# A change to a kernel

A Trainium2 kernel in raw Bass. Each change is traced through the code before it is run; then its result is given, and at the end why.

## The inputs

From the reference program:

~~~python
D_MODEL = 1024
BATCH = 1
SEQ = 256
DEPTH = 1
HEAD_DIM = 64
SCALE = HEAD_DIM ** -0.5
NEG_INF = -1e30
EPS = 1e-6
A_GROUPS = ((128, 1), (512, 4), (2048, 16))
A_HEADS_PER_GROUP = 4
A_HEADS = A_HEADS_PER_GROUP * len(A_GROUPS)
A_WIDTH = A_HEADS * HEAD_DIM
A_OUT = A_HEADS_PER_GROUP * HEAD_DIM
A_BLOCK = max(w // d for w, d in A_GROUPS)
LRU_WIDTH = D_MODEL // 2
LRU_BLOCKS = 8
LRU_BLOCK_DIM = LRU_WIDTH // LRU_BLOCKS
CONV_WIDTH = 4
LRU_C = 8.0
C_HEADS = 8
C_WIDTH = C_HEADS * HEAD_DIM
MOBA_BLOCK = 256
MOBA_TOPK = 3
MOBA_Q_CHUNK = 32
REL_BUCKETS = 32
REL_MAX_DIST = 2048
REL_HEADS = A_HEADS + C_HEADS
FFN_HIDDEN = -(-8 * D_MODEL // (3 * 256)) * 256
IN_SIZES = (A_WIDTH, A_WIDTH, A_WIDTH, LRU_WIDTH, LRU_WIDTH, C_WIDTH, C_WIDTH, C_WIDTH, 3 * D_MODEL)
IN_COLS = sum(IN_SIZES)
DEPTH_2 = 2
ROPE_THETA = 10000.0
Q_BLOCK = 128
A_HEADS_2 = 8
A_KV_HEADS = 2
A_WINDOW = 128
B_HEADS = 4
IDX_HEADS = 4
IDX_DIM = 64
IDX_TOPK_MAX = 256
C_HEADS_2 = 4
C_NOPE = 64
def setup_inputs(seed=0):
    out = dict(first_inputs(seed))
    for name, value in second_inputs(seed + 1).items():
        if name != "x":
            out[name + "_2"] = value
    return out
def setup_inputs(seed=0):
    import zlib
    import numpy as np
    out = dict(_drawn_inputs(seed))
    spreads = {}
    factors = {'lru_ba': 8.0,
     'lru_bx': 6.514,
     'attn_sinks_2': 5.63,
     'c_q_norm_g_2': 4.216,
     'c_kv_norm_g_2': 8.0}
    for name, (base, spread) in spreads.items():
        noise = np.random.default_rng([zlib.crc32(name.encode()), seed]).standard_normal(out[name].shape)
        drawn = base * np.exp(spread * noise) if base else spread * noise
        out[name] = jnp.asarray(drawn.astype(out[name].dtype))
    for name, factor in factors.items():
        out[name] = (out[name] * factor).astype(out[name].dtype)
    return out
~~~

## The kernel

This version passes the check below. Parts that the changes do not touch are left out, as marked.

~~~python
import math
from contextlib import ExitStack
import numpy as np
import concourse.bass as bass
from concourse import mybir
F32 = mybir.dt.float32
F32R = mybir.dt.float32r
ALU = mybir.AluOpType
ACT = mybir.ActivationFunctionType
AX = mybir.AxisListType
P = 128
S = 256
TT = S // P
D = 1024
KD = D // P
NEG = -1e30
SEL = -3e38
HD = 64
# ... lines 19 to 27 left out
SCALE = HD ** -0.5
# ... lines 29 to 39 left out
TW = 2048
COL_TILES = [0, 3, 6, 1, 4, 7, 2, 5, 8] + list(range(9, 31))
N_COL = len(COL_TILES)
G_LATE = 28
T_PA, T_PB, T_PC, T_WO = 31, 32, 34, 36
T_FFN = 40
FFN_E = FFN // 256
T_L = T_FFN + 3 * FFN_E
L_TILES = 66
# ... lines 49 to 73 left out
        for part in range(parts_of(kind, e)):
# ... lines 75 to 85 left out
def moe_tile(l, kind, e, part=0):
# ... lines 87 to 94 left out
    count = 0
# ... lines 96 to 100 left out
    before = [m for m in range(n) if raw_slot(m) == raw_slot(n)]
    return before[-1] + 1 if before else 0
L_COLS = [4, 5, 6, 7, 0, 1, 2, 3]
L_WIDTHS = [min(256, IN2 - tile * 256) for tile in L_COLS]
J_COL = [0, 1, 2, 3, 4, 5, 7, 9]
# ... lines 106 to 119 left out
C_ID, C_MC, C_MA, C_CC, C_SS, C_CC16, C_SS16, C_TRI, C_G8 = 0, 128, 384, 640, 768, 896, 960, 1024, 1040
# ... lines 121 to 161 left out
def rows_of(ap, n=P):
    return bass.AP(ap.tensor, ap.offset, [[0, n]] + [list(x) for x in ap.ap])
class Chain:
    def __init__(self, eng, sem, base=0, per=0, turn=0):
        self.eng, self.sem, self.base, self.per, self.turn, self.n = eng, sem, base, per, turn, 0
    def __call__(self, ins, apart=None):
# ... lines 168 to 175 left out
def build(nc, I, out):
    with ExitStack() as ctx:
# ... lines 178 to 181 left out
        ps = ctx.enter_context(nc.psum_tensor("ps", [P, 8, 512], F32))
# ... lines 183 to 185 left out
        whi = sb("whi", [P, 3, TW], F32R)
        wlo = sb("wlo", [P, 3, TW], F32R)
        act_hi = sb("act_hi", [P, KD, S], F32R)
        act_lo = sb("act_lo", [P, KD, S], F32R)
# ... lines 190 to 195 stand in the diff
        pt = sb("pt", [P, 768])
# ... lines 197 to 202 left out
        def carve(at, *shape):
            n = int(np.prod(shape))
            assert at + n <= arena_w
            v = arena[:, at:at + n]
            if len(shape) == 2:
                return v.rearrange("p (a b) -> p a b", a=shape[0])
            if len(shape) == 3:
                return v.rearrange("p (a b c) -> p a b c", a=shape[0], b=shape[1])
            return v
        R1, R2, R3 = 0, 30 * 256, 50 * 256
# ... lines 213 to 219 left out
        qc = carve(R2 + 2048, 4, S)
        kc = carve(R2 + 3072, 4, S)
        vc = carve(R2 + 4096, TT, C_HEADS * HD)
# ... lines 223 to 229 stand in the diff
        gb = carve(R3 + 1040, LC, S)
# ... lines 231 to 248 left out
        o1 = o0 + 3072
        cn = carve(o1, TT, C_QR + C_KVR)
        q_c = carve(o1 + 768, TT, 384)
        kv_c = carve(o1 + 1536, TT, 512)
        kcat = carve(o1 + 2560, TT, 4, 96)
# ... lines 254 to 259 stand in the diff
        o2 = o1 + 7424
# ... lines 261 to 280 left out
        one_g = carve(m1 + 336, TT, 4)
        gates_t = carve(m1 + 344, TT, N_EXP)
        g4 = carve(m1 + 376, TT, 4)
        key = carve(m1 + 384, 4)
# ... lines 285 to 296 left out
        xt_hi, xt_lo = (x[:, 0:8, :].rearrange("p a b -> p (a b)").rearrange("p (t d) -> p t d", t=TT) for x in (mix_hi, mix_lo))
# ... lines 298 to 303 left out
        f_t = carve(R1 + 512, 512)
# ... lines 305 to 313 left out
        rstd = tiny(2)
# ... lines 315 to 336 left out
        g_col = sb("g_col", [P, 3 * KD])
# ... lines 338 to 343 left out
        hi_made, lo_made, tile_used = sem("hi_made"), sem("lo_made"), sem("tile_used")
        ring_free = sem("ring_free")
# ... lines 346 to 348 left out
        tr_full, tr_hi, tr_lo = sem("tr_full"), sem("tr_hi"), sem("tr_lo")
        var_ready, rstd_ready = sem("var_ready"), sem("rstd_ready")
        x_in, c_in, init_in, prm_in, lru_in, gln_in = ([sem("x_in0"), sem("x_in1")], sem("c_in"), sem("init_in"), sem("prm_in"),
                                                       sem("lru_in"), sem("gln_in"))
        g_in = sem("g_in")
        gmix_in, gmix_full, gmix_col, sq_sum, warm_rows, diag_set = (sem("gmix_in"), sem("gmix_full"), sem("gmix_col"), sem("sq_sum"),
                                                                     sem("warm_rows"), sem("diag_set"))
        k_full, k_hi, k_lo, x_added, gcol2 = sem("k_full"), sem("k_hi"), sem("k_lo"), sem("x_added"), sem("gcol2")
# ... lines 357 to 360 left out
        sc_full, l_ready, p_ready, pt_full, pt_ready, pv_full, o_ready = (
            sem("sc_full"), sem("l_ready"), sem("p_ready"), sem("pt_full"), sem("pt_ready"), sem("pv_full"), sem("o_ready"))
# ... lines 363 to 369 left out
        g_full, u_full, silu_done, t_ready, hid_h, hid_l = (
            sem("g_full"), sem("u_full"), sem("silu_done"), sem("t_ready"), sem("hid_h"), sem("hid_l"))
# ... lines 372 to 377 left out
        rt_full, rt_exp, sc_turned, one_ready, counted, ord_ready, put_ready = (
            sem("rt_full"), sem("rt_exp"), sem("sc_turned"), sem("one_ready"), sem("counted"), sem("ord_ready"), sem("put_ready"))
        xt_h, xt_l, xg_full, xg_h, xg_l = sem("xt_h"), sem("xt_l"), sem("xg_full"), sem("xg_h"), sem("xg_l")
# ... lines 381 to 391 left out
        def apart(eng, semaphore, value):
# ... lines 393 to 395 left out
            with eng.register() as awaited:
# ... lines 397 to 402 stand in the diff
                heads = [g * A_PER + i for g in range(A_GROUPS)]
# ... lines 404 to 462 left out
        def _(sp):
            def load(c, v, n, src):
# ... lines 465 to 473 left out
                sp.dma_start(d, src).then_inc(raw_in[raw_slot(c + 3 * v) if isinstance(v, int) else c % 3], 16)
            w_in = I["w_in"][0].rearrange("(k p) c -> p k c", p=P)
            for t in range(TT):
                sp.dma_start(x_tok[:, t, :], I["x"][0, t * P:(t + 1) * P, :]).then_inc(x_in[t], 16)
            for n, tile in enumerate(COL_TILES):
                load(n, 0, TW, w_in[:, :, tile * 256:(tile + 1) * 256])
            load(T_PA, 0, TW, I["p_a"][0].rearrange("(k p) c -> p k c", p=P))
            for j in range(2):
# ... lines 482 to 489 stand in the diff
            w_dn = I["w_down"][0].rearrange("(a k p) c -> a p k c", k=2, p=P)
# ... lines 491 to 503 left out
            def load_gate_up(n, row, k0, kk):
# ... lines 505 to 507 left out
                for i, w in enumerate(w_gate_up):
                    d = raw_of(n)[:, i * kk * 256:(i + 1) * kk * 256].rearrange("p (k c) -> p k c", k=kk)
                    sp.dma_start(d, w[row][:, k0:k0 + kk, :]).then_inc(raw_in[raw_slot(n)], 16)
            for l in range(LAYERS):
                t0 = T_L + l * L_TILES
                for n, tile in enumerate(L_COLS):
# ... lines 514 to 517 left out
                    if n == 6:
                        load(t0 + J_UKV, 0, 512, I["w_ukv_2"][l])
                for j in range(4):
# ... lines 521 to 526 stand in the diff
                sp.dma_start(ln_g, rows_of(I["ln2_g_2"][l])).then_inc(gln_in, 16)
                sp.dma_start(ln_b, rows_of(I["ln2_b_2"][l])).then_inc(gln_in, 16)
                sp.wait_ge(ord_ready, l + 1)
                first = {}
# ... lines 531 to 535 left out
                def gate_up(e, half):
                    kind = "AB"[half]
                    kk = 4 // parts_of(kind, e)
# ... lines 539 to 543 left out
                        load(moe_tile(l, "D", e, part), 0, 2 * c, w_d[row(e)][:, :, part * c:(part + 1) * c])
# ... lines 545 to 672 left out
        def _(pe):
            link = Chain(pe, pe_seq)
            def tile_ready(c, v=0):
                pe.wait_ge(lo_made, v * 3 + (c + 1))
            def three(o, ah, al, bh, bl, first, last):
                pe.matmul(o, ah, bh, start=first, stop=False)
                pe.matmul(o, ah, bl, start=False, stop=False)
                return pe.matmul(o, al, bh, start=False, stop=last)
            def cols_tile(c, v, bank, n, rows, parts=(0, 1)):
                tile_ready(c, v)
                s = c % 3
                wh = whi[:, s, 0:KD * n].rearrange("p (k c) -> p k c", k=KD)
                wl = wlo[:, s, 0:KD * n].rearrange("p (k c) -> p k c", k=KD)
                for part in parts:
                    m = slice(part * P, (part + 1) * P)
                    for k in range(KD):
                        f, g = k == 0, k == KD - 1
                        if rows:
                            o = ps[:, bank, part * 256:part * 256 + n]
                            last = three(o, act_hi[:, k, m], act_lo[:, k, m], wh[:, k, :], wl[:, k, :], f, g)
                        else:
                            o = ps[:, bank, part * 256:(part + 1) * 256]
                            last = three(o, wh[:, k, m], wl[:, k, m], act_hi[:, k, :], act_lo[:, k, :], f, g)
                if parts[-1] == 1:
                    last.then_inc(tile_used, 1)
            def down_tile(c, v, hi, lo, first, last):
                tile_ready(c, v)
                s = c % 3
                wh = whi[:, s, :].rearrange("p (k c) -> p k c", k=2)
                wl = wlo[:, s, :].rearrange("p (k c) -> p k c", k=2)
                for t in range(TT):
                    for half in range(2):
                        for k in range(2):
                            m, n = slice(t * P, (t + 1) * P), slice(half * 512, half * 512 + 512)
                            o = ps[:, 4 + 2 * t + half, :]
                            f, g = first and k == 0, last and k == 1
                            a, b, cc, d = hi[:, k, m], lo[:, k, m], wh[:, k, n], wl[:, k, n]
                            pe.matmul(o, a, cc, start=f, stop=False)
                            pe.matmul(o, a, d, start=False, stop=False)
                            x = pe.matmul(o, b, cc, start=False, stop=g)
                        if last and not (t and half):
                            x.then_inc(early_out, 1)
                x.then_inc(tile_used, 1)
            def turn(src, t, before):
                for half in range(2):
                    pe.wait_ge(tok_ready, before + 2 * t + half + 1)
                    for i in range(4):
                        k = 4 * half + i
                        x = pe.transpose(ps[:, 2 * t + half, i * P:(i + 1) * P], src[:, t, k * P:(k + 1) * P], ident)
                    x.then_inc(tr_full, 1)
# ... lines 723 to 740 left out
            def keep_warm(bank, n, rows=idle_rows):
                for _ in range(n):
                    pe.matmul(ps[:, bank, :].rearrange("p (a b) -> p a b", a=2), rows[:, 0, 0:P], rows, start=True, stop=True)
# ... lines 744 to 754 left out
            def values(u, n):
                pe.wait_ge(pt_ready, n + 1)
                if not (isinstance(n, int) and n < 2):
                    pe.wait_ge(o_ready, n - 1)
                o, kts = pv_at(u), u["w"] // P
                for i in range(u["n"]):
                    for kt in range(kts):
# ... lines 762 to 764 left out
                        else:
# ... lines 766 to 776 stand in the diff
                    o = ps[:, 4 + k // 2, (k % 2) * S + t * P:(k % 2) * S + (t + 1) * P]
# ... lines 778 to 788 stand in the diff
                wl = wlo[:, c % 3, :].rearrange("p (k c) -> p k c", k=KD)
                m = slice(0, P)
                o = ps[:, 0, 0:256]
                pe.wait_ge(hi_made, c + 1)
                for k in range(KD):
                    if k % 2 == 0:
                        pe.wait_ge(k_hi, pairs + k // 2 + 1)
# ... lines 796 to 804 left out
            for s in range(N_COL):
# ... lines 806 to 851 left out
                if s == 28:
                    pe.wait_ge(o_ready, 14)
                    pe.wait_ge(pt_ready, 14)
                    for q in range(6):
                        src = o_a[:, :, q * P:(q + 1) * P] if q < 2 else o_c[:, :, (q - 2) * P:(q - 1) * P]
                        for t in range(TT):
# ... lines 858 to 877 stand in the diff
            pe.wait_ge(p_read, 1)
            project(T_PC, (0, 1), 4, 6)
            project(T_PC + 1, (2, 3), 4, 6)
            pe.wait_ge(p_read, 3)
            for j in range(4):
# ... lines 883 to 891 stand in the diff
                    if first:
# ... lines 893 to 896 left out
                    if not first:
                        pe.wait_ge(t_ready, e)
# ... lines 899 to 905 stand in the diff
                with pe.Fori(2, count) as e:
                    gate_up(c0 - 1, v0 + e, e)
                    down(c0 + 1, v0 + e, e, False, False)
                down(c0 + 3 * count - 1, v0, count, False, True)
            experts(T_FFN, 0, FFN_E)
# ... lines 911 to 943 stand in the diff
                    x.then_inc(tb_full, 1)
                def tb_wait(b):
                    pe.wait_ge(tb_free, l * 9 + b)
                def pairs(c0, n):
                    return [h[:, t, c0 + i * P:c0 + (i + 1) * P] for i in range(n) for t in range(TT)]
                def doubled(which):
                    return [twice[which][:, t, :] for t in range(TT)]
# ... lines 951 to 957 stand in the diff
                    tile_ready(T_L + J_UQ, v)
                    s = (T_L + J_UQ) % 3
                    wh = whi[:, s, 0:768].rearrange("p (k c) -> p k c", k=2)
                    wl = wlo[:, s, 0:768].rearrange("p (k c) -> p k c", k=2)
# ... lines 962 to 965 left out
                    x.then_inc(tile_used, 1)
                def up_keys():
                    tile_ready(T_L + J_UKV, v)
                    s = (T_L + J_UKV) % 3
                    for t in range(TT):
# ... lines 971 to 977 stand in the diff
                turns(pairs(IQ, 2) + doubled(0))
# ... lines 979 to 1092 left out
                for half in range(2):
                    pe.wait_ge(tr_hi, l * 12 + 7 + half)
                    route(1, half, (0, 1))
                    pe.wait_ge(tr_lo, l * 12 + 7 + half)
                    x = route(1, half, (2,))
                x.then_inc(tile_used, 1)
                pe.wait_ge(rt_exp, l + 1)
                for t in range(TT):
                    x = pe.transpose(ps[:, 5, t * 16:(t + 1) * 16], gt_sb[:, t * P:(t + 1) * P], ident[0:16, 0:16])
                x.then_inc(sc_turned, 1)
# ... lines 1103 to 1116 stand in the diff
                        for q in range(3):
# ... lines 1118 to 1126 left out
                def half_hidden(kind, p):
                    e = MOE_SEQ[p]
                    parts = parts_of(kind, e)
                    kk = 4 // parts
                    xs_hi, xs_lo = (act_hi, act_lo) if wide(e) else (xg_hi, xg_lo)
                    for part in range(parts):
                        n = moe_tile(l, kind, e, part)
                        tile_ready(n)
                        wh = whi[:, n % 3, 0:TW // parts].rearrange("p (two k c) -> p two k c", two=2, k=kk)
                        wl = wlo[:, n % 3, 0:TW // parts].rearrange("p (two k c) -> p two k c", two=2, k=kk)
# ... lines 1137 to 1172 left out
                        n = moe_tile(l, "D", e, part)
# ... lines 1174 to 1198 left out
                    n = moe_tile(l, "D", MOE_SEQ[N_EXP - 1])
# ... lines 1200 to 1236 left out
                tile_ready(moe_tile(l, "D", MOE_SEQ[N_EXP - 1]))
# ... lines 1238 to 1246 left out
        def _(act):
# ... lines 1248 to 1290 left out
            for k in range(KD):
                act.wait_ge(k_full, k // 2 + 1)
                x = act.activation(act_hi[:, k, :], ps[:, 4 + k // 2, (k % 2) * S:(k % 2 + 1) * S], ACT.Copy, scale=g_col[:, k:k + 1])
                if k % 2:
                    x.then_inc(k_hi, 1)
            def sum_squares(nth):
                for t in range(TT):
                    for half in range(2):
# ... lines 1299 to 1309 stand in the diff
            def evac(s):
                act.wait_ge(tile_used, s + 1)
                ct = COL_TILES[s]
                src = ps[:, s % 2, :].rearrange("p (a b) -> p a b", a=2)
                if ct < 3:
                    dst = qa[:, 2 * ct:2 * ct + 2, :]
                elif ct < 6:
                    dst = ka[:, 2 * (ct - 3):2 * (ct - 3) + 2, :]
                elif ct < 9:
                    dst = va[:, :, (ct - 6) * 256:(ct - 5) * 256]
                elif ct < 11:
# ... lines 1321 to 1323 left out
                    dst = xbp[:, 2 * (ct - 9):2 * (ct - 9) + 2, 3:3 + S]
                elif ct < 13:
                    dst = gb[:, 2 * (ct - 11):2 * (ct - 11) + 2, :]
                elif ct < 15:
                    dst = qc[:, 2 * (ct - 13):2 * (ct - 13) + 2, :]
# ... lines 1329 to 1410 left out
            def experts(c0, v0, count):
                def silu(e, c, v):
                    act.wait_ge(tile_used, v * 3 + (c + 1))
# ... lines 1414 to 1424 stand in the diff
                hidden(0, None, 0)
                split_hi(c0 + 4, v0)
# ... lines 1427 to 1429 left out
                def body(e, last):
# ... lines 1431 to 1434 left out
                    if not last:
                        split_hi(c0 + 3, v0 + e)
                with act.Fori(2, count - 1) as e:
# ... lines 1438 to 1444 stand in the diff
                if l == 0:
# ... lines 1446 to 1452 stand in the diff
                act.dma_start(sinks, rows_of(I["attn_sinks_2"][l])).then_inc(lay_in, 16)
                act.dma_start(c_g[:, 0:C_QR], rows_of(I["c_q_norm_g_2"][l])).then_inc(lay_in, 16)
                act.dma_start(c_g[:, C_QR:C_QR + C_KVR], rows_of(I["c_kv_norm_g_2"][l])).then_inc(lay_in, 16)
                act.dma_start(rbias, rows_of(I["router_bias_2"])).then_inc(lay_in, 16)
                def evac_h(n):
                    act.wait_ge(tile_used, l * L_TILES + (T_L + J_COL[n] + 1))
                    c0, src = L_COLS[n] * 256, ps[:, (N_COL + n) % 2, :].rearrange("p (a b) -> p a b", a=2)
                    if c0 < AK:
                        dst = h[:, :, 0:512].rearrange("p t (j b d) -> p t j b d", b=2, d=HD)[:, :, :, c0 // 256, :]
                        src = src.rearrange("p a (j d) -> p a j d", d=HD)
                    else:
                        dst, src = h[:, :, c0:c0 + L_WIDTHS[n]], src[:, :, 0:L_WIDTHS[n]]
# ... lines 1465 to 1558 left out
                def hidden(p):
                    act.wait_ge(m_turned, l * 16 + p + 1)
                    n = 2 if wide(MOE_SEQ[p]) else 1
                    act.activation(hs_hi[:, 0:n, :, :].rearrange("p s c q -> p (s c q)"), ps[:, 2, 0:n * 256], ACT.Copy)\
                        .then_inc(m_hi2, 1)
# ... lines 1564 to 1567 left out
                    act.wait_ge(tile_used, moe_used(l, "D", e))
# ... lines 1569 to 1599 left out
        def _(dve):
            link = Chain(dve, dve_seq)
            def split_lo(c, v=0, n=TW):
                dve.wait_ge(hi_made, v * 3 + (c + 1))
                dve.tensor_tensor(wlo[:, c % 3, 0:n], raw_of(c, v)[:, 0:n], whi[:, c % 3, 0:n].bitcast(F32), ALU.subtract)\
                    .then_inc(lo_made, 1)
# ... lines 1606 to 1618 left out
            def half_of(half):
                return slice(half * 512, half * 512 + 512)
# ... lines 1621 to 1625 left out
                lk(dve.scalar_tensor_tensor(out=p, in0=scores_at(u), scalar=u["scale"], in1=u["bias"], op0=ALU.mult, op1=ALU.add))
# ... lines 1627 to 1636 left out
            def outs(u, n, lk):
# ... lines 1638 to 1645 left out
                r = spread(rden[:, slot, 0:m], 2, HD)
# ... lines 1647 to 1654 stand in the diff
            dve.wait_ge(gmix_full, 1)
            dve.tensor_copy(g_col[:, 0:KD], ps[:, 2, 0:KD]).then_inc(gmix_col, 1)
            dve.wait_ge(c_in, 16)
            for t in range(TT):
                dve.wait_ge(rstd_ready, t + 1)
                dve.tensor_scalar(diag[:, t, :], ident, rstd[:, t:t + 1], None, ALU.mult).then_inc(diag_set, 1)
            split_lo(0)
            dve.wait_ge(gmix_col, 1)
            for k in range(KD):
                dve.wait_ge(k_hi, k // 2 + 1)
# ... lines 1665 to 1774 left out
            def add_and_factor(used, nth):
# ... lines 1776 to 1779 left out
                def mean_square(t):
                    dve.wait_ge(sq_sum, 4 * nth - 2 + 2 * t + 2)
                    link(dve.tensor_tensor(var[:, t:t + 1], squares[:, 2 * t:2 * t + 1], squares[:, 2 * t + 1:2 * t + 2], ALU.add))
                    dve.tensor_scalar(var[:, t:t + 1], var[:, t:t + 1], 1.0 / D, EPS_RMS, ALU.mult, ALU.add).then_inc(var_ready, 1)
                def diagonal(t):
                    dve.wait_ge(rstd_ready, 2 * nth + t + 1)
                    dve.tensor_scalar(diag2[:, t, :], ident, rstd[:, t:t + 1], None, ALU.mult).then_inc(diag_set, 1)
# ... lines 1787 to 1790 left out
                add(1, 1)
# ... lines 1792 to 1801 stand in the diff
                        x.then_inc(k_lo, 1)
# ... lines 1803 to 1805 left out
            def experts(c0, v0, count):
                def product(e, c, v):
                    dve.wait_ge(tile_used, v * 3 + (c + 1))
                    if not (isinstance(e, int) and e == 0):
                        dve.wait_ge(hid_l, e)
                    up = ps[:, 1, :].rearrange("p (a b) -> p a b", a=2)
                    t3 = f_t.rearrange("p (a b) -> p a b", a=2)
# ... lines 1813 to 1822 stand in the diff
                hidden(0)
                split_lo(c0 + 4, v0)
# ... lines 1825 to 1827 left out
                def body(e, last):
# ... lines 1829 to 1832 left out
                    if not last:
                        split_lo(c0 + 3, v0 + e)
                with dve.Fori(2, count - 1) as e:
# ... lines 1836 to 1848 stand in the diff
                def split(j):
                    split_lo(T_L + j, v, L_SIZES.get(j, TW))
                def norm_stats(q, c0, n):
                    for t in range(TT):
# ... lines 1853 to 1860 left out
                        else:
# ... lines 1862 to 1872 stand in the diff
                split(5)
                dve.wait_ge(ring_free, l * 8 + (N_COL + 4))
# ... lines 1875 to 1921 left out
                def mix_turned(half):
                    for t in range(TT):
                        dve.wait_ge(tr_hi, (l * 3) * 4 + (2 * half + t + 1))
                        m = mix_lo[:, 4 * half:4 * half + 4, t * P:(t + 1) * P]
                        dve.tensor_tensor(m, ps[:, MIX_BANK[half][t], :].rearrange("p (k c) -> p k c", k=4),
                                          mix_hi[:, 4 * half:4 * half + 4, t * P:(t + 1) * P].bitcast(F32), ALU.subtract).then_inc(tr_lo, 1)
                nu = l * U_PER + U_L0
                for i in range(U_PER + 3):
# ... lines 1930 to 1935 left out
                    if i == U_PER + 1:
# ... lines 1937 to 1945 stand in the diff
                        dve.scalar_tensor_tensor(out=x_tok[:, t, c], in0=x_tok[:, t, c], scalar=rstd[:, t:t + 1], in1=ln_b[:, c],
                                                 op0=ALU.mult, op1=ALU.add).then_inc(tok_ready, 2 // parts)
# ... lines 1948 to 1953 left out
                for t in range(TT):
# ... lines 1955 to 1968 left out
                    dve.wait_ge(rstd_ready, l * 4 + 7 + t)
# ... lines 1970 to 1978 stand in the diff
                lk(dve.reciprocal(sc, sc))
# ... lines 1980 to 1999 left out
                lk(dve.tensor_tensor(gsum, gsum, cntg, ALU.max))
# ... lines 2001 to 2008 stand in the diff
                                            op0=ALU.mult, op1=ALU.add))
# ... lines 2010 to 2015 stand in the diff
                lk(dve.tensor_reduce(pos, place, AX.X, ALU.add))
# ... lines 2017 to 2048 left out
                def hidden(p):
                    dve.wait_ge(m_hi2, l * 16 + p + 1)
                    n = 2 if wide(MOE_SEQ[p]) else 1
                    w = lambda x: x[:, 0:n, :, :].rearrange("p s c q -> p (s c q)")
                    dve.tensor_tensor(w(hs_lo), ps[:, 2, 0:n * 256], w(hs_hi).bitcast(F32), ALU.subtract).then_inc(m_lo2, 1)
# ... lines 2054 to 2064 left out
                            dve.wait_ge(tile_used, moe_used(l, "D", MOE_SEQ[p]))
# ... lines 2066 to 2096 left out
                def add_out(t, half):
                    if t and half:
                        dve.wait_ge(tile_used, moe_used(l, "D", MOE_SEQ[N_EXP - 1]))
# ... lines 2100 to 2104 left out
                    add_out(0, half)
                spread_of(lk, 0, EPS_LN, False)
# ... lines 2107 to 2124 stand in the diff
        "p_b", "p_c", "w_out", "g_ffn", "w_gu", "w_down", "g_final", "w_in_2", "attn_sinks_2", "c_q_norm_g_2",
        "c_kv_norm_g_2", "w_uq_2", "w_ukv_2", "w_out_2", "ln1_g_2", "ln1_b_2", "w_router_2", "router_bias_2",
# ... lines 2127 to 2142 left out
~~~

## The check

Each version is built for the chip and then run in the instruction-level simulator with its race detector on. The run must end, and the outputs must be finite and agree with the reference within bounds. A version can fail by a data race, a semaphore race, a deadlock, NaN or inf, wrong values, a read of memory that it has not written, or a refusal by the build. The simulator fills memory that was never written with NaN and refuses most reads of bytes that still belong to an earlier tile. The race detector takes semaphore waits and drains, with what follows from them, as order. Queue order serves between TensorE's matmuls and transposes, except in the row-tile case below; on another engine it does not order a compute instruction's write after an earlier compute instruction's read, whatever the distance. It also counts as data races, when nothing orders them, two engines on one PSUM bank and 32-partition quadrant, reads included; two matmuls from different row tiles of one tiling mode into one bank and quadrant; and two Pool instructions in which different Q7 cores both read or both write the same 16 partitions, the cores being counted from each operand's start partition. A wait on an engine's compute instruction covers its earlier compute instructions. Most reads of SBUF or PSUM bytes last written under another tensor's name are refused, padding included.

## Change 1, to the kernel above

~~~diff
--- before.py
+++ after.py
@@ -190,6 +190,7 @@
         mix_hi = sb("mix_hi", [P, 10, S], F32R)
         mix_lo = sb("mix_lo", [P, 10, S], F32R)
         hid_hi, hid_lo = mix_hi[:, 8:10, :], mix_lo[:, 8:10, :]
+        hid2_hi, hid2_lo = mix_hi[:, 0:2, :], mix_lo[:, 0:2, :]
         x_tok = sb("x_tok", [P, TT, D])
         cst = sb("cst", [P, C_ALL])
         pbuf = sb("pbuf", [P, 2, 768])
@@ -223,7 +224,6 @@
         merged = carve(R2, KD, S)
         diag2 = carve(R2 + 2048, TT, P)
         squared = [carve(at, 512) for at in (R2 + 2304, R2 + 2816, R2 + 3328, R1 + 1536)]
-        g_fin = carve(R2 + 4096, D)
         LP = S + 4
         xbp = carve(R3, LC, LP)
         lru_th = gelu_t
@@ -254,6 +254,7 @@
         qc_t = carve(o1 + 3328, 4, S)
         twice = [carve(o1 + 3328, TT, P), carve(o1 + 10240, TT, P)]
         kc_t = carve(o1 + 4352, 4, S)
+        g_fin = carve(o1, D)
         ln_g = carve(o1 + 3328, D)
         ln_b = carve(o1 + 4352, D)
         mix_tok = carve(o1 + 5376, TT, D)
@@ -397,6 +398,10 @@
                 eng.reg_mov(awaited, value)
                 eng.wait_ge(c_in, 16)
                 eng.wait_ge(semaphore, awaited)
+        def turned_at(k, m, apart):
+            if apart and m.start:
+                return ps[:, 6 + k // 4, (k % 4) * P:(k % 4 + 1) * P]
+            return ps[:, 2 + k // 2, (k % 2) * S + m.start:(k % 2) * S + m.stop]
         def unit_first(u):
             if u < 8:
                 i, t = u // 2, 1 - u % 2
@@ -482,8 +487,6 @@
                 load(T_PB + j, 0, TW, I["p_b"][0].rearrange("(k p) c -> p k c", p=P)[:, :, j * 512:(j + 1) * 512])
             for j in range(2):
                 load(T_PC + j, 0, TW, I["p_c"][0].rearrange("(k p) c -> p k c", p=P)[:, :, j * 512:(j + 1) * 512])
-            sp.wait_ge(o_ready, 14)
-            sp.dma_start(g_fin, rows_of(I["g_final"])).then_inc(g_in, 16)
             for j in range(4):
                 load(T_WO + j, 0, TW, I["w_out"][0].rearrange("(a k p) c -> a p k c", k=2, p=P)[j])
             w_gu = I["w_gu"][0].rearrange("(k p) c -> p k c", p=P)
@@ -521,6 +524,8 @@
                     load(t0 + J_WO + j, 0, TW, w_o2[l * 4 + j])
                 load(t0 + J_RT, 0, 128, w_rt)
                 sp.wait_ge(o_ready, l * U_PER + (U_L0 + U_PER))
+                if l == 0:
+                    sp.dma_start(g_fin, rows_of(I["g_final"])).then_inc(g_in, 16)
                 sp.dma_start(ln_g, rows_of(I["ln1_g_2"][l])).then_inc(gln_in, 16)
                 sp.dma_start(ln_b, rows_of(I["ln1_b_2"][l])).then_inc(gln_in, 16)
                 sp.wait_ge(tok_ready, l * 8 + 4)
@@ -766,11 +771,12 @@
                             oo, f, g = o[:, i * HD:(i + 1) * HD], kt == 0, kt == kts - 1
                         x = pe.matmul(oo, pt[:, b * P:(b + 1) * P], u["v"][i][kt], start=f, stop=g)
                 x.then_inc(pv_full, 1)
+            pe.wait_ge(warm_rows, 1)
+            keep_warm(3, 12)
             pe.wait_ge(c_in, 16)
             pe.wait_ge(gmix_in, 16)
             pe.transpose(ps[:, 2, 0:KD], g_rows, ident[0:KD, 0:KD]).then_inc(gmix_full, 1)
-            pe.wait_ge(warm_rows, 1)
-            keep_warm(3, 5)
+            keep_warm(3, 6)
             for t in range(TT):
                 pe.wait_ge(diag_set, t + 1)
                 for k in range(KD):
@@ -778,11 +784,11 @@
                     x = pe.matmul(o, x_tok[:, t, k * P:(k + 1) * P], diag[:, t, :], start=True, stop=True)
                     if t == TT - 1 and k % 2:
                         x.then_inc(k_full, 1)
-            def turn_scaled(t, signal):
+            def turn_scaled(t, apart, signal):
                 for k in range(KD):
-                    o = ps[:, 2 + k // 2, (k % 2) * S + t * P:(k % 2) * S + (t + 1) * P]
+                    o = turned_at(k, slice(t * P, (t + 1) * P), apart)
                     x = pe.matmul(o, x_tok[:, t, k * P:(k + 1) * P], diag2[:, t, :], start=True, stop=True)
-                    if signal and k % 2:
+                    if signal and k % (4 if apart and t else 2) == (3 if apart and t else 1):
                         x.then_inc(k_full, 1)
             def first_tile(c, pairs):
                 wh = whi[:, c % 3, :].rearrange("p (k c) -> p k c", k=KD)
@@ -858,20 +864,23 @@
                             b = 2 * q + t
                             x = pe.transpose(ps[:, (2, 3, 6)[b // 4], (b % 4) * P:(b % 4 + 1) * P], src[:, t, :], ident)
                     x.then_inc(ot_full, 1)
-            def project(c, banks_, kk, k0):
+            def project(c, banks_, kk, k0, last_bank=None):
                 tile_ready(c)
                 w = TW // kk
                 wh = whi[:, c % 3, :].rearrange("p (k c) -> p k c", k=kk)
                 wl = wlo[:, c % 3, :].rearrange("p (k c) -> p k c", k=kk)
-                for ct in range(w // P):
+                order = range(w // P) if last_bank is None else list(range(2, w // P)) + [0, 1]
+                for ct in order:
+                    if last_bank is not None and ct == 0:
+                        pe.wait_ge(ring_free, last_bank)
                     o = ps[:, banks_[ct // 2], (ct % 2) * 256:(ct % 2) * 256 + 256]
                     m = slice(ct * P, (ct + 1) * P)
                     for k in range(kk):
                         x = three(o, wh[:, k, m], wl[:, k, m], mix_hi[:, k0 + k, :], mix_lo[:, k0 + k, :], k == 0, k == kk - 1)
                 x.then_inc(tile_used, 1)
-            pe.wait_ge(ring_free, N_COL)
+            pe.wait_ge(ring_free, N_COL - 1)
             pe.wait_ge(ot_lo, 3)
-            project(T_PA, (0, 1, 2, 3), 2, 0)
+            project(T_PA, (0, 1, 2, 3), 2, 0, N_COL)
             pe.wait_ge(hb_lo, 1)
             project(T_PB, (4, 5), 4, 2)
             project(T_PB + 1, (6, 7), 4, 2)
@@ -883,9 +892,10 @@
                 pe.wait_ge(m_lo, j // 2 + 1)
                 down_tile(T_WO + j, 0, act_hi[:, 2 * j:2 * j + 2, :], act_lo[:, 2 * j:2 * j + 2, :], j == 0, j == 3)
             for t in range(TT):
-                keep_warm(0, (6, 2)[t], mix_hi[:, 0:2, :])
+                if t == 0:
+                    keep_warm(0, 6, mix_hi[:, 0:2, :])
                 pe.wait_ge(diag_set, TT + t + 1)
-                turn_scaled(t, t == 1)
+                turn_scaled(t, False, t == 1)
             def experts(c0, v0, count):
                 def gate_up(c, v, e):
                     first = isinstance(e, int) and e == 0
@@ -899,7 +909,7 @@
                     cols_tile(c + 1, v, 1, 256, False)
                 def down(c, v, e, first, last):
                     pe.wait_ge(hid_l, e)
-                    down_tile(c, v, hid_hi, hid_lo, first, last)
+                    down_tile(c, v, hid2_hi if last else hid_hi, hid2_lo if last else hid_lo, first, last)
                 gate_up(c0, v0, 0)
                 gate_up(c0 - 1, v0 + 1, 1)
                 down(c0 + 1, v0 + 1, 1, True, False)
@@ -911,33 +921,29 @@
             for l in range(LAYERS):
                 v = l * (L_TILES // 3)
                 lk = link
-                for t in range(TT):
-                    if l == 0:
-                        keep_warm(0, (6, 0)[t])
+                if l == 0:
+                    keep_warm(0, 6)
+                    for t in range(TT):
                         pe.wait_ge(diag_set, 2 * TT + t + 1)
-                        if t:
-                            pe.wait_ge(k_lo, 12)
-                        turn_scaled(t, True)
-                        if t == 0:
-                            tile_ready(T_L)
-                            wh, wl = (x[:, T_L % 3, :].rearrange("p (k c) -> p k c", k=KD) for x in (whi, wlo))
-                            for k in range(KD):
-                                pe.wait_ge(k_lo, 8 + k // 2 + 1)
-                                three(ps[:, N_COL % 2, 0:256], act_hi[:, k, 0:P], act_lo[:, k, 0:P], wh[:, k, :], wl[:, k, :],
+                        turn_scaled(t, True, True)
+                    tile_ready(T_L)
+                    wh, wl = (x[:, T_L % 3, :].rearrange("p (k c) -> p k c", k=KD) for x in (whi, wlo))
+                    for t in range(TT):
+                        m = slice(t * P, (t + 1) * P)
+                        for k in range(KD):
+                            pe.wait_ge(k_lo, 8 + 4 * t + k // 2 + 1)
+                            x = three(ps[:, N_COL % 2, t * 256:(t + 1) * 256], act_hi[:, k, m], act_lo[:, k, m], wh[:, k, :], wl[:, k, :],
                                       k == 0, k == KD - 1)
-                        continue
-                    if t == 0:
-                        keep_warm(2, 20)
-                    turn(x_tok, t, l * 8 - 4)
-                    if t == 0:
-                        keep_warm(4, 8)
-                        pe.wait_ge(tr_lo, l * 12 - 2)
-                        cols_tile(T_L, v, N_COL % 2, L_WIDTHS[0], True, (0,))
-                cols_tile(T_L + 1, v, (N_COL + 1) % 2, L_WIDTHS[1], True, (0,))
-                if l == 0:
-                    pe.wait_ge(k_lo, 16)
+                    x.then_inc(tile_used, 1)
                 else:
+                    keep_warm(2, 4)
+                    turn(x_tok, 0, l * 8 - 4)
+                    keep_warm(4, 6)
+                    pe.wait_ge(tr_lo, l * 12 - 2)
+                    cols_tile(T_L, v, N_COL % 2, L_WIDTHS[0], True, (0,))
+                    turn(x_tok, 1, l * 8 - 4)
                     pe.wait_ge(tr_lo, l * 12)
+                    cols_tile(T_L, v, N_COL % 2, L_WIDTHS[0], True, (1,))
                 def turns(items, b0=2, k=P):
                     for b, src in enumerate(items):
                         x = pe.transpose(banks(b0, b0 + 2)[0:k, b * P:(b + 1) * P], src, ident)
@@ -951,7 +957,7 @@
                 def columns(n, parts=(0, 1)):
                     if n >= 2:
                         pe.wait_ge(ring_free, l * 8 + (N_COL + n - 1))
-                    cols_tile(T_L + J_COL[n], v, (N_COL + n) % 2, L_WIDTHS[n], True, (1,) if n < 2 else parts)
+                    cols_tile(T_L + J_COL[n], v, (N_COL + n) % 2, L_WIDTHS[n], True, parts)
                 def up_queries():
                     pe.wait_ge(idx_relu, l + 1)
                     pe.wait_ge(cn_lo, l + 1)
@@ -971,7 +977,7 @@
                         m = slice(t * P, (t + 1) * P)
                         x = three(ps[:, 6 + t, :], mix_hi[:, 2, m], mix_lo[:, 2, m], whi[:, s, 0:512], wlo[:, s, 0:512], True, True)
                     x.then_inc(tile_used, 1)
-                for n in range(3):
+                for n in range(1, 3):
                     columns(n)
                 columns(3, (0,))
                 pe.wait_ge(rope_done, l * 5 + 1)
@@ -1103,14 +1109,14 @@
                 keep_warm(7, 12)
                 pe.wait_ge(one_ready, l + 1)
                 ones, upper = cst[:, C_ONE:C_ONE + P], cst[:, C_UP:C_UP + P]
+                pe.matmul(ps[:, 5, 32:36], ones, one_g[:, 0, :], start=True, stop=False)
+                pe.matmul(ps[:, 5, 32:36], ones, one_g[:, 1, :], start=False, stop=True).then_inc(counted, 1)
                 pe.matmul(ps[:, 6, 0:8], upper, one_g.rearrange("p t g -> p (t g)"), start=True, stop=False)
-                pe.matmul(ps[:, 6, 4:8], ones, one_g[:, 0, :], start=False, stop=True)
-                pe.matmul(ps[:, 6, 8:12], ones, one_g[:, 0, :], start=True, stop=False)
-                pe.matmul(ps[:, 6, 8:12], ones, one_g[:, 1, :], start=False, stop=True).then_inc(counted, 1)
+                pe.matmul(ps[:, 6, 4:8], ones, one_g[:, 0, :], start=False, stop=True).then_inc(counted, 1)
                 xk_hi, xk_lo = (x.rearrange("p t (k d) -> p t k d", k=KD) for x in (xt_hi, xt_lo))
                 keep_warm(7, 10)
                 pe.wait_ge(put_ready, l + 1)
-                pe.wait_ge(xt_l, l * 2 + 2)
+                pe.wait_ge(xt_l, l * 3 + 3)
                 for k in range(KD):
                     if k == KD - 1:
                         pe.wait_ge(g4_l, l + 1)
@@ -1299,11 +1305,10 @@
                         act.wait_ge(x_added, 4 * nth - 4 + 2 * t + half + 1)
                         act.activation(squared[2 * t + half], x_tok[:, t, half * 512:half * 512 + 512], ACT.Square,
                                        accum_out=squares[:, 2 * t + half:2 * t + half + 1]).then_inc(sq_sum, 1)
-            def scaled_hi(g0, pairs, m):
+            def scaled_hi(g0, pairs, m, apart=False):
                 for k in range(KD):
-                    act.wait_ge(k_full, pairs + k // 2 + 1)
-                    x = act.activation(act_hi[:, k, m], ps[:, 2 + k // 2, (k % 2) * S + m.start:(k % 2) * S + m.stop], ACT.Copy,
-                                       scale=g_col[:, g0 + k:g0 + k + 1])
+                    act.wait_ge(k_full, pairs + k // (4 if apart and m.start else 2) + 1)
+                    x = act.activation(act_hi[:, k, m], turned_at(k, m, apart), ACT.Copy, scale=g_col[:, g0 + k:g0 + k + 1])
                     if k % 2:
                         x.then_inc(k_hi, 1)
             split_hi(1)
@@ -1414,11 +1419,11 @@
                     if not (isinstance(e, int) and e == 0):
                         act.wait_ge(t_ready, e)
                     act.activation(f_silu, ps[:, 0, :], ACT.Silu).then_inc(silu_done, 1)
-                def hidden(e, c, v):
+                def hidden(e, c, v, dst=hid_hi):
                     act.wait_ge(t_ready, e + 1)
                     if c is not None:
                         act.wait_ge(tile_used, v * 3 + (c + 1))
-                    act.activation(hid_hi, f_t.rearrange("p (a b) -> p a b", a=2), ACT.Copy).then_inc(hid_h, 1)
+                    act.activation(dst, f_t.rearrange("p (a b) -> p a b", a=2), ACT.Copy).then_inc(hid_h, 1)
                 silu(0, c0, v0)
                 split_hi(c0 + 2, v0)
                 split_hi(c0 + 3, v0)
@@ -1438,7 +1443,7 @@
                     body(e, False)
                 body(count - 1, True)
                 split_hi(T_L)
-                hidden(count - 1, c0 - 2, v0 + count)
+                hidden(count - 1, None, 0, hid2_hi)
             experts(T_FFN, 0, FFN_E)
             for l in range(LAYERS):
                 v = l * (L_TILES // 3)
@@ -1446,7 +1451,7 @@
                     split_hi(T_L + 1)
                     sum_squares(2)
                     for t in range(TT):
-                        scaled_hi(2 * KD, 8 + 4 * t, slice(t * P, (t + 1) * P))
+                        scaled_hi(2 * KD, 8 + 4 * t, slice(t * P, (t + 1) * P), True)
                 else:
                     turned_hi(l * 3 - 1, act_hi)
                     act.wait_ge(tok_ready, l * 8)
@@ -1647,8 +1652,8 @@
                 if u["one_bank"]:
                     src, r = (x.rearrange("p (b j) e -> p b j e", b=2) for x in (src, r))
                 dve.tensor_tensor(o, src, r, ALU.mult).then_inc(o_ready, 1)
-            dve.wait_ge(x_in[0], 16)
-            dve.tensor_copy(mix_hi[:, 8:10, :].rearrange("p a b -> p (a b)"), x_tok[:, 0, 0:512]).then_inc(warm_rows, 1)
+            link(dve.memset(pt[:, 0:512], 1.0))
+            dve.tensor_copy(mix_hi[:, 8:10, :].rearrange("p a b -> p (a b)"), pt[:, 0:512]).then_inc(warm_rows, 1)
             for t in range(TT):
                 dve.wait_ge(sq_sum, t + 1)
                 dve.tensor_scalar(var[:, t:t + 1], squares[:, t:t + 1], 1.0 / D, EPS_RMS, ALU.mult, ALU.add).then_inc(var_ready, 1)
@@ -1792,10 +1797,10 @@
                 diagonal(0)
                 mean_square(1)
                 return diagonal
-            def scaled_lo(g0, pairs, m):
+            def scaled_lo(g0, pairs, m, apart=False):
                 for k in range(KD):
                     dve.wait_ge(k_hi, pairs + k // 2 + 1)
-                    x = dve.scalar_tensor_tensor(out=act_lo[:, k, m], in0=ps[:, 2 + k // 2, (k % 2) * S + m.start:(k % 2) * S + m.stop],
+                    x = dve.scalar_tensor_tensor(out=act_lo[:, k, m], in0=turned_at(k, m, apart),
                                                  scalar=g_col[:, g0 + k:g0 + k + 1], in1=act_hi[:, k, m].bitcast(F32),
                                                  op0=ALU.mult, op1=ALU.subtract)
                     if k % 2:
@@ -1813,10 +1818,9 @@
                     s3 = f_silu.rearrange("p (a b) -> p a b", a=2)
                     dve.wait_ge(silu_done, e + 1)
                     dve.tensor_tensor(t3, up, s3, ALU.mult).then_inc(t_ready, 1)
-                def hidden(e):
+                def hidden(e, hi=hid_hi, lo=hid_lo):
                     dve.wait_ge(hid_h, e + 1)
-                    dve.tensor_tensor(hid_lo, f_t.rearrange("p (a b) -> p a b", a=2), hid_hi.bitcast(F32),
-                                      ALU.subtract).then_inc(hid_l, 1)
+                    dve.tensor_tensor(lo, f_t.rearrange("p (a b) -> p a b", a=2), hi.bitcast(F32), ALU.subtract).then_inc(hid_l, 1)
                 split_lo(c0 + 2, v0)
                 product(0, c0 + 1, v0)
                 split_lo(c0 + 3, v0)
@@ -1836,13 +1840,13 @@
                     body(e, False)
                 body(count - 1, True)
                 split_lo(T_L)
-                hidden(count - 1)
+                hidden(count - 1, hid2_hi, hid2_lo)
             experts(T_FFN, 0, FFN_E)
             split_lo(T_L + 1)
             diagonal = add_and_factor(T_L, 2)
-            scaled_lo(2 * KD, 8, slice(0, P))
             diagonal(1)
-            scaled_lo(2 * KD, 12, slice(P, S))
+            scaled_lo(2 * KD, 8, slice(0, P), True)
+            scaled_lo(2 * KD, 12, slice(P, S), True)
             def layer(l, last):
                 v = l * (L_TILES // 3)
                 lk = link
@@ -1862,11 +1866,6 @@
                             ins.then_inc(cn_var, 1)
                 split(2)
                 split(3)
-                if l == 0:
-                    dve.wait_ge(g_in, 16)
-                    for t in range(TT):
-                        dve.scalar_tensor_tensor(out=x_tok[:, t, :], in0=x_tok[:, t, :], scalar=rstd[:, t:t + 1], in1=g_fin,
-                                                 op0=ALU.mult, op1=ALU.mult)
                 split(4)
                 dve.wait_ge(ring_free, l * 8 + (N_COL + 3))
                 norm_stats(0, CQ, C_QR)
@@ -1937,9 +1936,14 @@
                         split(11)
                 split(12)
                 mix_turned(1)
+                if l == 0:
+                    dve.wait_ge(g_in, 16)
+                    for t in range(TT):
+                        lk(dve.scalar_tensor_tensor(out=x_tok[:, t, :], in0=x_tok[:, t, :], scalar=rstd[:, t:t + 1], in1=g_fin,
+                                                    op0=ALU.mult, op1=ALU.mult))
                 split(13)
-                def layer_norm(t, parts=2):
-                    for part in range(parts):
+                def layer_norm(t, parts=2, only=None):
+                    for part in range(parts) if only is None else only:
                         c = slice(part * D // parts, (part + 1) * D // parts)
                         lk(dve.scalar_tensor_tensor(out=x_tok[:, t, c], in0=x_tok[:, t, c], scalar=mv[:, t, 0:1], in1=ln_g[:, c],
                                                     op0=ALU.subtract, op1=ALU.mult))
@@ -1970,9 +1974,10 @@
                     layer_norm(t, 1 + t)
                 for half in range(2):
                     turned_lo_half(l * 3 + 1, 1, half)
-                for t in range(TT):
+                def rest_of(t, c):
                     dve.wait_ge(xt_h, l * 2 + t + 1)
-                    dve.tensor_tensor(xt_lo[:, t, :], x_tok[:, t, :], xt_hi[:, t, :].bitcast(F32), ALU.subtract).then_inc(xt_l, 1)
+                    dve.tensor_tensor(xt_lo[:, t, c], x_tok[:, t, c], xt_hi[:, t, c].bitcast(F32), ALU.subtract).then_inc(xt_l, 1)
+                rest_of(0, slice(0, D))
                 dve.wait_ge(sc_turned, l + 1)
                 sc, bi, _ = rt
                 lk(dve.tensor_scalar(sc, ps[:, 5, 0:32].rearrange("p (t e) -> p t e", t=TT), 1.0, None, ALU.add))
@@ -2001,8 +2006,9 @@
                 beaten(gsum, 2)
                 ranks(2, cntg)
                 dve.tensor_scalar(flat(one_g), cntg, 0.5, None, ALU.is_lt).then_inc(one_ready, 1)
-                dve.wait_ge(counted, l + 1)
-                lk(dve.scalar_tensor_tensor(out=key, in0=ps[:, 6, 8:12], scalar=4.0, in1=cst[:, C_G8:C_G8 + 4],
+                rest_of(1, half_of(0))
+                dve.wait_ge(counted, l * 2 + 1)
+                lk(dve.scalar_tensor_tensor(out=key, in0=ps[:, 5, 32:36], scalar=4.0, in1=cst[:, C_G8:C_G8 + 4],
                                             op0=ALU.mult, op1=ALU.add))
                 lk(dve.tensor_reduce(kmax, key, AX.X, ALU.max))
                 lk(dve.scalar_tensor_tensor(out=vec8, in0=cst[:, C_SGN:C_SGN + 8], scalar=kmax, in1=cst[:, C_G8:C_G8 + 8],
@@ -2010,6 +2016,8 @@
                 dve.tensor_scalar(vec8, vec8, 3, None, ALU.bitwise_and).then_inc(ord_ready, 1)
                 dve.wait_ge(ord_ready, l + 1)
                 lk(dve.scalar_tensor_tensor(out=at_g, in0=vec8[:, 0:4], scalar=1.0, in1=vec8[:, 0:4], op0=ALU.min, op1=ALU.add))
+                rest_of(1, half_of(1))
+                dve.wait_ge(counted, l * 2 + 2)
                 lk(dve.scalar_tensor_tensor(out=place, in0=spread(at_g, 1, TT), scalar=float(P),
                                             in1=ps[:, 6, 0:8].rearrange("p (t g) -> p t g", t=TT), op0=ALU.mult, op1=ALU.add))
                 lk(dve.tensor_tensor(place, place, one_g, ALU.mult))
@@ -2107,18 +2115,20 @@
                 add_out(1, 0)
                 dve.wait_ge(gln_in, l * 64 + 64)
                 dve.wait_ge(rstd_ready, l * 4 + 9)
-                layer_norm(0)
+                layer_norm(0, only=(0,) if last else (0, 1))
                 add_out(1, 1)
                 spread_of(lk, 1, EPS_LN, False)
-                if not last:
+                if last:
+                    layer_norm(0, only=(1,))
+                else:
                     for half in range(2):
                         turned_lo_half(l * 3 + 2, 0, half)
-                    split_lo(T_L + 1, v + L_TILES // 3)
                 dve.wait_ge(rstd_ready, l * 4 + 10)
                 layer_norm(1)
                 if not last:
                     for half in range(2):
                         turned_lo_half(l * 3 + 2, 1, half)
+                    split_lo(T_L + 1, v + L_TILES // 3)
             for l in range(LAYERS):
                 layer(l, l == LAYERS - 1)
 _INS = ["x", "rel_bias", "g_mix", "w_in", "conv_w", "conv_b", "lru_wa", "lru_ba", "lru_wx", "lru_bx", "lru_lam", "p_a",
~~~

### Trace

1. The hunks in the diff's order.
- `hid2_hi/lo` name `mix_hi/lo[:, 0:2, :]`.
- `g_fin` moves to `carve(o1, D)`; its DMA moves behind layer 0's last `o_ready`.
- `turned_at` places transposed blocks: for `apart` with t=1, banks 6 and 7, four k per bank; otherwise banks 2 to 5, two k per bank.
- The PE start waits `warm_rows` first, 12 then 6 warm matmuls in bank 3; DVE fills the rows from a `pt` memset.
- `turn_scaled` signals `k_full` every four k for apart t=1.
- `project` takes bank 0 last and waits `ring_free`.
- The last `down` uses `hid2`; ACT and DVE `hidden` write it.
- The layer start on PE does both turns, then tile T_L in both parts; `columns` starts from n=1.
- The router counts go to bank 5 columns 32:36 and bank 6, with `counted` twice per layer; `xt_l` three times.
- `scaled_hi` and `scaled_lo` gain `apart`; `diagonal(1)` moves before both `scaled_lo`.
- The g_final scaling of `x_tok` moves after `mix_turned(1)`; `layer_norm` gains `only`; `split_lo(T_L + 1)` moves later.

2. Start rows. `link(dve.memset(pt[:, 0:512], 1.0))` is chained before the `tensor_copy`, and PE waits `warm_rows` before `keep_warm(3, 12)`. PE needs no x data there. DVE's dropped `x_in[0]` wait is replaced by the `sq_sum` wait, whose ACT producer read x. `pt` is 768 wide, so 0:512 fits.

3. `project`. N_COL is 31. Column tile 30 sits in bank 0, tile 29 in bank 1. With kk=2, w is 1024 and ct runs 2..7, 0, 1 over banks 1, 2, 3, 0. `ring_free >= 30` releases bank 1, and `pe.wait_ge(ring_free, last_bank)` with 31 comes before ct=0 touches bank 0. The last matmul in the new order carries `tile_used`.

4. `hid2`. The early write by ACT drops the `tile_used` wait. Does it overwrite what the previous `down` reads? That one reads slices 8:10, the new one is 0:2, and PE's earlier readers of 0:2 (`project`, `keep_warm(0, 6, ...)`) precede later PE signals that ACT awaited. `hid_h` and `hid_l` still count once per expert.

5. Apart turns, PE side. Bank 6/7 was last read by `add(1, ...)` on DVE. `add(1, 1)` stands before `diagonal(0)`, so PE's wait `diag_set >= 6` covers those reads. Then t=0 gives four `k_full` increments (9 to 12), at k=1, 3, 5, 7. Then t=1 increments at k=3 and k=7, giving 13 and 14.
ACT with pairs=12 waits 12 + k//4 + 1, so 13 for k=0..3 and 14 for k=4..7. PE has finished bank 6 before ACT reads it. The counts agree.

6. Apart turns, the two readers. Can ACT and DVE be in one bank together?
For t=0: `turned_at` gives bank 2 for k=0, 1. ACT reads both, then `k_hi` rises, then DVE reads bank 2 while ACT is in bank 3. They are separate.
For t=1: k=0, 1, 2, 3 are all in bank 6, at columns 0, 128, 256, 384. ACT issues k=0, then k=1 with `if k % 2: x.then_inc(k_hi, 1)`, which takes `k_hi` to 13. ACT goes straight on to k=2 and k=3, since its wait `k_full >= 13` is already met.
DVE's `dve.wait_ge(k_hi, pairs + k // 2 + 1)` with pairs=12 and k=0 asks for 13, and then reads `turned_at(0, m, True)`, which is bank 6. Nothing in either printed loop orders this DVE read against ACT's reads of k=2 and k=3 in bank 6, on all four quadrants. The same happens in bank 7: `k_hi` 15 lets DVE read k=4 beside ACT's k=6.
The Trainium skill's PSUM page says that a ScalarE read with a VectorE read on one bank and quadrant collides even at disjoint columns. The check counts reads too.

7. Could something else order them? DVE may be delayed by `scaled_lo(..., slice(0, P), True)`, but that is timing. ACT waits on no DVE signal within `scaled_hi`, and DVE's only condition is `k_hi`. `diagonal(1)` comes earlier. The pair stays unordered: a PSUM bank conflict.

8. `diagonal(1)` before `scaled_lo`: it waits `rstd_ready` 6. ACT calls `sum_squares(2)` before `scaled_hi`, and DVE has issued `mean_square(1)` already. If rstd is made in left-out lines with no wait on a later DVE signal, there is no cycle; those lines are not printed.

9. Layer start. `k_lo` waits are 9..12 and 13..16, matching two `scaled_lo` of four each. T_L in bank 1 has one `tile_used`. Layer 1 uses parts (0,) then (1,), again one increment. `columns(1)` goes to bank 0, and `split_lo(T_L + 1)` is still issued before DVE needs anything from it.

10. Router. The bank 5 group starts after `one_ready`, which follows DVE's read of columns 0:32. The bank 6 group does `start=True` over 0:8 and adds into 4:8. DVE reads bank 5 at `counted` 2l+1 while PE writes bank 6, a different bank. It reads bank 6 at 2l+2. `xt_l` gets three increments, and the wait is 3l+3.

11. `g_fin`. It covers o1 to o1+1024, over `cn` and part of `q_c`, loaded after layer 0's last `o_ready`. DVE waits `g_in` 16 and chains both scalings with `lk`. Whether `rstd` or the o1 area has another user in between lies in left-out lines. `layer_norm(only=...)` covers halves 0 and 1 once each.

12. Weighing. The counts and moved waits close where printed. The one open access is on every schedule unordered: ACT's reads of k=2, 3 against DVE's reads of k=0, 1 in bank 6 (and their likes in bank 7), because `k_hi` rises per two k while the bank now holds four. The run should be stopped by the race detector at the start of layer 0, before any value could matter.

Verdict before the run: it fails with a data race (chance of passing: 7 in 100).

### Result

The version failed with a data race.

~~~text
PsumBankConflict: PSUM bank conflict (core 0): DVE READ(ps) and the earlier Activation READ(ps) both use PSUM bank 6, partitions 0-31, and nothing orders them: the earlier instruction is Activation instruction #228 and engine DVE is only synchronized with Activation instructions through #226.
Prior Instruction I-8443 : ACT Activation wait:S[k_full]>=13 out=[dt.float32r@act_hi_set+896:[[2048, 128], [1, 128]]] in=[dt.float32@ps_set+3456:[[4096, 128], [1, 128]], 0, dt.float32@g_col_set+19:[[24, 128], [1, 1]], 0] func=ActivationFunctionType.Copy  update:S[k_hi]++1
Current Instruction I-9878 : DVE TensorScalarPtr wait:S[k_hi]>=13 out=[dt.float32r@act_lo_set+128:[[2048, 128], [1, 128]]] in=[dt.float32@ps_set+3072:[[4096, 128], [1, 128]], dt.float32@g_col_set+16:[[24, 128], [1, 1]], dt.float32@act_hi_set+128:[[2048, 128], [1, 128]]] op0=AluOpType.mult reverse0=False op1=AluOpType.subtract reverse1=False apply_transpose=False is_tensor_scalar_addr=False is_scalar_tensor_tensor=True is_tensor_tensor_scan=False negate_second_output=False 
~~~

## Trying a fix

Step 6 found it. Activation #228 is ACT's read at k=3 (offset 3456, scale 19); DVE's read is k=0 (offset 3072, scale 16), both in bank 6. Its `k_hi` wait for 13 covers only #226, k=1. DVE needs 14 for bank 6 and, for the same slip in bank 7, 16.

~~~diff
--- before.py
+++ after.py
@@ -1800,5 +1800,5 @@
             def scaled_lo(g0, pairs, m, apart=False):
                 for k in range(KD):
-                    dve.wait_ge(k_hi, pairs + k // 2 + 1)
+                    dve.wait_ge(k_hi, pairs + (2 * (k // 4) + 2 if apart and m.start else k // 2 + 1))
                     x = dve.scalar_tensor_tensor(out=act_lo[:, k, m], in0=turned_at(k, m, apart),
                                                  scalar=g_col[:, g0 + k:g0 + k + 1], in1=act_hi[:, k, m].bitcast(F32),
~~~

With `pairs` 12 DVE waits for 14 at k=0 to 3 and for 16 at k=4 to 7, after ACT's last read of each bank. ACT reaches both counts without a DVE signal from `scaled_lo`, so no cycle arises, and `k_lo` still ends at 16. PE's wait for 16 covers DVE's reads. The remaining risk is a hidden second fault, in the moved `g_fin`, the later use of `rstd` or the reordered router, whose other users are partly left out. Chance of passing: 82 in 100.

The patched version passed the check.

The run confirms that the longer `k_hi` wait cures the fault; the patched version was not run on a chip. The wait gives up only the forbidden overlap in banks 6 and 7, and no part of the change. "covers only #226" is too narrow: the message says "through #226". The run does not prove the left-out uses of `g_fin` and `rstd` or the router order, at which the forecast guessed. No printed line shows another place to mend.

## Why change 1 failed

The deciding rule stands in the check's text and in the Trainium skill's PSUM page: a ScalarE read and a VectorE read in one bank and quadrant collide even at disjoint columns, and the colliding reads mostly return wrong data. Before the change each bank held two k, so a step of `k_hi` meant that ACT had left it. A chip would be harmed whenever the two reads overlap (not run).

The trace in hindsight. Steps 6 and 7 decided it and hold: step 6 gave the pair of readers, and step 7 closed the escape by timing. Step 1's "does both turns, then tile T_L in both parts" holds for layer 0 only: the printed `else` branch for the later layer turns t=0, runs part `(0,)`, then turns t=1 and runs part `(1,)`. Step 9 names the wrong engine for `split_lo(T_L + 1)`: its reader is PE, which waits `lo_made` in `tile_ready`, and not DVE.

Step 8 rested on left-out lines for where rstd is made, and step 11 for other users of the o1 area and of `rstd`. Step 4 leaned on an ordering only partly printed. The patched version differs from the failing one only in the wait and passes, so the simulator found no fault in those places; that settles nothing about a chip.

To carry over. When a change packs more blocks into one PSUM bank, recount every semaphore that hands the bank from one engine to another: every access of the first engine to the same bank and 32-partition quadrant, read or write, must be ordered before or after the second engine's access, and not only its access to the block wanted.
